# A change to a kernel

A Trainium2 kernel in raw Bass. Each change is traced through the code before it is run; then its result is given, and at the end why.

## The inputs

From the reference program:

~~~python
D_MODEL = 1024
BATCH = 1
SEQ = 512
DEPTH = 1
HG_HEADS = 4
HG_KDIM = 128
HG_VDIM = 128
HG_KWIDTH = HG_HEADS * HG_KDIM
HG_WIDTH = HG_HEADS * HG_VDIM
DA_HEADS = 4
DA_HEAD_DIM = 64
DA_WIDTH = DA_HEADS * 2 * DA_HEAD_DIM
MIX_WIDTH = HG_WIDTH + DA_WIDTH
IN_SIZES = (HG_KWIDTH, HG_KWIDTH, HG_WIDTH, HG_WIDTH, DA_WIDTH, DA_WIDTH, DA_WIDTH)
IN_WIDTH = sum(IN_SIZES)
D_FF = -(-8 * D_MODEL // (3 * 256)) * 256
CHUNK = 64
Q_BLOCK = 128
EPS = 1e-6
N_MOD = 6
HEAD_DIM = 64
NSA_HEADS = 8
NSA_KV_GROUPS = 2
NSA_REP = NSA_HEADS // NSA_KV_GROUPS
SB_HEADS = 8
CMP_BLOCK = 32
CMP_STRIDE = 16
CMP_HIDDEN = 2 * HEAD_DIM
SEL_BLOCK = 64
SEL_TOPK = 8
WINDOW = 512
SEL_Q_CHUNK = 64
D_FF_2 = -(-8 * D_MODEL // (3 * 256)) * 256
RMS_EPS = 1e-6
NEG_INF = -1e30
FORCE_PRIORITY = 1e4
ATTN_SCALE = 1.0 / math.sqrt(HEAD_DIM)
NSA_Q_DIM = NSA_HEADS * HEAD_DIM
NSA_KV_DIM = 6 * NSA_KV_GROUPS * HEAD_DIM
NSA_GATE_DIM = 3 * NSA_HEADS
SB_QKV_DIM = 3 * SB_HEADS * HEAD_DIM
def setup_inputs(seed=0):
    out = dict(first_inputs(seed))
    for name, value in second_inputs(seed + 1).items():
        if name != "x":
            out[name + "_2"] = value
    return out
def setup_inputs(seed=0):
    import zlib
    import numpy as np
    out = dict(_drawn_inputs(seed))
    spreads = {}
    factors = {'b_ada': 4.121,
     'norm1_w': 7.383,
     'hgrn_gnorm_w': 8.0,
     'diff_lambda_q1': 4.001,
     'diff_lambda_k1': 64.0,
     'diff_lambda_q2': 64.0,
     'diff_subln_w': 64.0,
     'norm2_w': 8.0,
     'cmp_pos_k_2': 200.0,
     'cmp_pos_v_2': 23.843,
     'diff_lambda_k2': 8.0}
    for name, (base, spread) in spreads.items():
        noise = np.random.default_rng([zlib.crc32(name.encode()), seed]).standard_normal(out[name].shape)
        drawn = base * np.exp(spread * noise) if base else spread * noise
        out[name] = __import__('jax').numpy.asarray(drawn.astype(out[name].dtype))
    for name, factor in factors.items():
        out[name] = (out[name] * factor).astype(out[name].dtype)
    return out
~~~

## The kernel

This version passes the check below. Parts that the changes do not touch are left out, as marked.

~~~python
from contextlib import ExitStack
import concourse.bass as bass
from concourse import mybir
F32 = mybir.dt.float32
F32R = mybir.dt.float32r
I32 = mybir.dt.int32
ALU = mybir.AluOpType
ACT = mybir.ActivationFunctionType
AX_X = mybir.AxisListType.X
ds = bass.ds
P = 128
T = 512
NT = T // P
D = 1024
KT = D // P
# ... lines 16 to 18 left out
NSA_H, GROUPS, REP, HD = 8, 2, 4, 64
# ... lines 20 to 30 left out
CLAMP, SQ_SCALE, SQ_BACK, SQ_OVER = 2.0 ** 64, 2.0 ** -34, 2.0 ** 68, 2.0 ** 60
B_ADA, NORM_A, NORM_B, NORM_F, LB, GNORM, SUBLN = 0, 48, 56, 64, 72, 80, 81
POS_K, POS_V = 72, 88
U1, H1, Y1 = 0, 1, 1
FRONT, FSLOTS, MSLOTS = 8, 8, 4
# ... lines 36 to 51 left out
def build(nc, t_in, out):
    PH, UNITS = plan()
    ctx = ExitStack()
    with ctx:
        base = 1280
        here = [base]
        def at(name, shape, dt=F32, where=None):
            n = 4
            for s in shape[1:]:
                n *= s
            off = here[0] if where is None else where
            if where is None:
                here[0] += (n + 31) // 32 * 32
            return nc.alloc_sbuf_tensor_at(name, shape, dt, offset=off)
        res = at("res", [P, KT, T])
        u_at = here[0]
        uh = at("uh", [P, KT, T], F32R)
        ul = at("ul", [P, KT, T], F32R)
# ... lines 70 to 76 left out
        ones = at("ones", [P, P])
        vt1 = at("vt1", [P, P])
        vt2 = at("vt2", [P, P])
        mod1 = at("mod1", [P, 48])
        mod2 = at("mod2", [P, 48])
        gain = at("gain", [P, 4, KT])
        lamv = at("lamv", [P, 4, HD])
        tiny = at("tiny", [P, 64])
        n_at = here[0]
        ssq = at("ssq", [P, T])
        sq = at("sq", [P, 2, T])
        rstd = at("rstd", [P, T])
        tn = at("tn", [P, 4, T])
        here[0] += 256
        r_at = here[0]
        K2 = 4 * T
# ... lines 93 to 98 stand in the diff
        fh = [at(f"fh{n}", [P, KT * P], F32R, where=w + 2 * K2) for n, w in enumerate(f_at)]
        p1 = at("p1", [P, 28, T], where=r_at)
        mixh = at("mixh", [P, KT, T], F32R, where=r_at + 28 * K2)
        mixl = at("mixl", [P, KT, T], F32R, where=r_at + 36 * K2)
        h_at = r_at + 28 * K2
# ... lines 104 to 178 left out
        lsc = tiny[:, 10:34]
        rv = tiny[:, 40:44]
        epst = tiny[:, 44:45]
        eps2, rcolr = tiny[:, 38:39], tiny[:, 34:38]
        std, rcol, stdr = tiny[:, 50:54], tiny[:, 54:58], tiny[:, 58:62]
        B = [ctx.enter_context(nc.psum_tensor(f"bank{i}", [P, T], F32)) for i in range(8)]
        def sem(name):
            return ctx.enter_context(nc.semaphore(name))
        x_in, vec_in, lam_in = [sem(f"x_in{j}") for j in range(NT)], sem("vec_in"), sem("lam_in")
# ... lines 188 to 194 stand in the diff
        w_in = [sem("w_in0"), sem("w_in1")]
        w_hi, w_split = sem("w_hi"), sem("w_split")
        unit_done = sem("unit_done")
        drain_a, drain_v = sem("drain_a"), sem("drain_v")
        sq_ok, ssq_ok = sem("sq_ok"), sem("ssq_ok")
        n_sum, n_std, n_col, n_rstd = sem("n_sum"), sem("n_std"), sem("n_col"), sem("n_rstd")
# ... lines 201 to 203 left out
        n_t, n_uh, n_ul = sem("n_t"), sem("n_uh"), sem("n_ul")
# ... lines 205 to 319 left out
        def _(sp):
            def load_unit(ph, i, c):
# ... lines 322 to 324 left out
                sp.wait_ge(w_split, u - 1)
                sp.dma_start(wraw[:, slot, 0:nk * P], src).then_inc(w_in[slot], 16)
            def load_mod(j):
                if j < 16 + MSLOTS:
                    sp.wait_ge(unit_done, FRONT + U1)
                else:
                    sp.wait_ge(mod_done, j - MSLOTS + 1)
                t = j % 48
                sp.dma_start(ada[:, j % MSLOTS, :], ADA[j // 48][t * P:(t + 1) * P, :]).then_inc(ada_in[j % MSLOTS], 16)
# ... lines 334 to 337 left out
            def load_front_mod(q):
                k, tile = q // 2, q // 2 + (0 if q % 2 else KT)
                if q >= FSLOTS:
                    sp.wait_ge(mod_done, q - FSLOTS + 1)
                sp.dma_start(ada0[:, q % FSLOTS, :], ADA[0][tile * P:(tile + 1) * P, :]).then_inc(ada0_in[q % FSLOTS], 16)
            def load_front_unit(n):
# ... lines 344 to 362 stand in the diff
                def body(i):
                    for c in range(ph.units):
                        load_unit(ph, i, c)
                        if isinstance(i, int):
# ... lines 367 to 372 left out
                else:
                    over(sp, name, body, peel=bool(tail))
# ... lines 375 to 384 left out
            def compress_weights():
                sp.wait_ge(n_rstd, 2)
                for n, (w1, w2) in enumerate((("cmp_w1_k_2", "cmp_w2_k_2"), ("cmp_w1_v_2", "cmp_w2_v_2"))):
                    sp.dma_start(w1c[:, n], t_in[w1][0].rearrange("(j p) h -> p j h", p=P)).then_inc(c_in, 16)
                    sp.dma_start(w2c[:, 2 * n, :], t_in[w2][0]).then_inc(c_in, 16)
# ... lines 390 to 402 left out
            for j in (0, 1, 2, 3):
                sp.wait_ge(o_row[j], 2)
                sp.dma_start(out[0, j * P:(j + 1) * P, :], outb[:, j, :]).then_inc(stored, 16)
            sp.wait_ge(stored, 16 * NT)
        @block.gpsimd
        def _(g):
# ... lines 409 to 421 left out
            def add_square(k, t):
                g.wait_ge(sq_ok, KT * (k - 1) + t + 1)
                if t == 1:
                    if k > 1:
                        g.wait_ge(n_sum, k - 1)
                    nc.gpsimd.tensor_tensor(ssq[:], sq[:, 0], sq[:, 1], ALU.add).then_inc(ssq_ok, 1)
                else:
                    g.wait_ge(ssq_ok, 6 * (k - 1) + t - 1)
                    nc.gpsimd.tensor_tensor(ssq[:], ssq[:], sq[:, t % 2], ALU.add).then_inc(ssq_ok, 1)
            def add_raw_square(t):
                g.wait_ge(sqr_ok, t + 1)
                if t == 1:
                    nc.gpsimd.tensor_tensor(ssr[:], sqr[:, 0], sqr[:, 1], ALU.add).then_inc(ssr_ok, 1)
                else:
                    g.wait_ge(ssr_ok, t - 1)
                    nc.gpsimd.tensor_tensor(ssr[:], ssr[:], sqr[:, t % 2], ALU.add).then_inc(ssr_ok, 1)
# ... lines 438 to 440 left out
            g.wait_ge(n_ul, KT)
# ... lines 442 to 455 left out
            g.wait_ge(n_ul, KT * 3)
            g.wait_ge(r_sum, 1)
            g.wait_ge(c_in, 64)
            for n, pos in enumerate((POS_K, POS_V)):
# ... lines 460 to 463 left out
                for level, k in enumerate((8, 4, 2, 1)):
                    g.wait_ge(c_pos, 5 * n + level + 1)
                    dst = wpos[:, 0:k] if k > 1 else wfin[:, n:n + 1]
                    nc.gpsimd.tensor_tensor(dst, wpos[:, 0:k], wpos[:, k:2 * k], ALU.add).then_inc(c_pos, 1)
# ... lines 468 to 493 left out
        def _(pe):
# ... lines 495 to 504 left out
            def passes_both(banks, slots, rh, rl, n_before):
                for k in range(KT):
                    pe.wait_ge(n_ul, n_before + k + 1)
# ... lines 508 to 585 left out
            def norm(k):
                pe.wait_ge(ssq_ok, 6 * k)
                for j in range(NT):
                    nc.tensor.matmul(B[4][:, j:j + 1], ssq[:, j * P:(j + 1) * P], ones[:, 0:1], start=(j == 0),
                                     stop=False, skip_group_check=True)
                pe.wait_ge(sq_ok, KT * k)
                for j in range(NT):
                    mm = nc.tensor.matmul(B[4][:, j:j + 1], sq[:, 1, j * P:(j + 1) * P], ones[:, 0:1], start=False,
                                          stop=(j == NT - 1), skip_group_check=True)
                mm.then_inc(n_sum, 1)
            def spread(bank, column, ready, n, signal):
                pe.wait_ge(ready, n)
                for j in range(NT):
                    mm = nc.tensor.transpose(bank[:, j * P:(j + 1) * P], column[:, j:j + 1].broadcast_to([P, P]),
# ... lines 600 to 609 stand in the diff
                nc.tensor.matmul(B[n][:], a[:, kk], uh[:, k, :], start=(k == 0), stop=False)
                nc.tensor.matmul(B[n][:], a[:, kk], ul[:, k, :], start=False, stop=False)
                mm = nc.tensor.matmul(B[n][:], b[:, kk], uh[:, k, :], start=False, stop=(k == KT - 1))
                if k == KT - 1:
                    mm.then_inc(unit_done, 1)
            for k in range(KT):
                begun = min(2 * k, FRONT)
# ... lines 617 to 623 stand in the diff
                for n in range(min(begun + 2, FRONT)):
                    front_tile(n, k)
            def a1_slot(p):
                ph = PH["a1"]
                for n, k in (divmod(x, KT) for x in range(SLOT_END[p - 1] if p else 0, SLOT_END[p])):
# ... lines 629 to 633 left out
                    nc.tensor.matmul(bank[:], a, uh[:, k, :], start=(k == 0), stop=False)
                    nc.tensor.matmul(bank[:], a, ul[:, k, :], start=False, stop=False)
                    mm = nc.tensor.matmul(bank[:], wl[:, slot, k * P:(k + 1) * P], uh[:, k, :], start=False,
# ... lines 637 to 639 left out
            for h in range(HEADS1):
                q, k, v = p1[:, h, :], p1[:, 4 + h, :], p1[:, 8 + h, :]
                pe.wait_ge(drain_a, max(FRONT, DRAINED[8 + h]))
# ... lines 643 to 793 left out
            out1_first(7)
            ph = PH["out1"]
            for t in range(KT):
                slot = take(ph, 0, t)
                if t < 3:
# ... lines 799 to 809 stand in the diff
                mm = nc.tensor.matmul(B[6][:, j:j + 1], ssr[:, j * P:(j + 1) * P], ones[:, 0:1], start=(j == 0),
                                      stop=(j == NT - 1), skip_group_check=True)
            mm.then_inc(r_sum, 1)
            simple("qa2", uh, ul, part=(0, 1))
            spread(B[6], rcolr, r_col, 1, r_rstd)
            pe.wait_ge(c_in, 64)
            pe.wait_ge(drain_a, PH["kc2"].a0 + 2)
            for n in range(2):
                for jj in range(16):
                    nc.tensor.matmul(B[4 + n][:, 0:GROUPS * NCMP].rearrange("p (g n) -> p g n", g=GROUPS),
                                     w1c[:, n, jj, :],
                                     kds[:, n, :, 2 * jj:2 * jj + CSTRIDE * (NCMP - 1) + 1:CSTRIDE],
                                     start=(jj == 0), stop=False, skip_group_check=True)
                pe.wait_ge(c_pos, 5 * n + 5)
                mm = nc.tensor.matmul(B[4 + n][:, CPAD * GROUPS:CPAD * GROUPS + 1], wfin[:, n, :], ones[:, 0:1],
                                      start=False, stop=True, skip_group_check=True)
                mm.then_inc(c_h, 1)
            simple("qa2", uh, ul, part=(1, 2))
# ... lines 828 to 907 left out
            def pair_output(m):
# ... lines 909 to 912 left out
                if first and br == 0:
                    for ab in range(2):
                        r = (2 * pair + ab) % REP
                        nc.tensor.matmul(B[0][64 * ab:64 * ab + 64, :], vc[CPAD * r:CPAD * (r + 1), pair // 2, :],
                                         wct[CPAD * r:CPAD * (r + 1), pair // 2, :], start=True, stop=False,
                                         skip_group_check=True)
# ... lines 919 to 972 left out
            for i in range(ph.iters):
                for c in range(4):
                    slot = take(ph, i, c)
                    if c < 2:
                        pe.wait_ge(drain_a, ph.a0 + max(0, 2 * i + c - 1))
                        passes(B[c], slot, KT, uh, ul, 0, True, True)
                    else:
                        pe.wait_ge(drain_v, ph.d0 + 2 * i + c - 3)
# ... lines 981 to 987 stand in the diff
            norm(4)
            pe.wait_ge(o_last, 1)
            for j in range(NT):
                mm = nc.tensor.transpose(B[5 + j % 2][:, j * P:(j + 1) * P],
# ... lines 992 to 994 left out
        def _(act):
            A = nc.scalar.activation
            def square(k, t, scale=SQ_ROOT):
# ... lines 998 to 1002 left out
                A(sq[:, t % 2], res[:, t, :], ACT.Square, scale=scale).then_inc(sq_ok, 1)
            def raw_square(t):
                if t >= 2:
                    act.wait_ge(ssr_ok, max(t - 2, 1))
                A(sqr[:, t % 2], res[:, t, :], ACT.Square, scale=SQ_ROOT).then_inc(sqr_ok, 1)
            def norm_std(k, bias=epst):
                act.wait_ge(n_sum, k)
                A(std, B[4][:, 0:NT], ACT.Sqrt, bias=bias).then_inc(n_std, 1)
            def norm_u(nu, shift):
                for t in range(KT):
                    act.wait_ge(n_t, KT * (nu - 1) + t + 1)
                    A(uh[:, t, :], tn[:, t % 4], ACT.Identity, bias=shift[:, t:t + 1]).then_inc(n_uh, 1)
# ... lines 1015 to 1029 left out
            def final_squares(k):
                ph = PH["down2"]
                for t in range(KT):
                    act.wait_ge(drain_v, ph.d0 + t + 1)
                    square(k, t)
                    if t < KT - 1:
                        if t >= 2:
                            act.wait_ge(o_t, t - 1)
                        A(resw[:, t % 2], res[:, t, :], ACT.Copy, scale=vt2[:, NORM_F + t:NORM_F + t + 1]).then_inc(o_n, 1)
                    if t:
                        act.wait_ge(o_t, t)
                        A(outb[:, :, (t - 1) * P:t * P], B[2 + (t - 1) % 2][:].rearrange("p (j f) -> p j f", j=NT),
                          ACT.Copy).then_inc(o_c, 1)
            def ffn(name, base):
                ph = PH[name]
                def body(i):
# ... lines 1046 to 1048 left out
                    A(hh[:, ds(i, 1), :].rearrange("p a t -> p (a t)"), hf[:, 0], ACT.Copy).then_inc(hh_ok, 1)
                over(act, name, body)
            act.wait_ge(c_land[0], 16)
            A(scb[:, 0, :], scb[:, 0, :], ACT.Silu).then_inc(c_silu, 1)
            nc.scalar.preload_act_table(ACT.Sqrt)
# ... lines 1054 to 1075 stand in the diff
                A(p1[:, TILES["a1"][n], :], B[(ph.u0 + n) % 2][:], ACT.Copy).then_inc(drain_a, 1)
            def log_decay(h):
                act.wait_ge(g_k, h + 1)
                A(ff[:], ff[:], ACT.Ln).then_inc(g_ln, 1)
            def exp_level(h, lv):
                act.wait_ge(g_x, 9 * h + lv + 1)
                if lv < 7:
                    m = LEVELS[lv]
                    xv = xx[:, lv % 2].rearrange("p (n c) -> p n c", c=2 * m)
                    A(xv[:, :, m:2 * m], xv[:, :, m:2 * m], ACT.Exp)
                    A(xv[:, :, 0:m], xv[:, :, 0:m], ACT.Exp, scale=-1.0).then_inc(g_e, 1)
                else:
                    src, dst = (bb[:], xx[:, 1]) if lv == 7 else (xx[:, 0], xx[:, 0])
                    A(dst, src, ACT.Exp).then_inc(g_e, 1)
# ... lines 1090 to 1092 left out
            for n, tile in enumerate(TILES["in1"]):
# ... lines 1094 to 1097 left out
                A(p1[:, tile, :], B[n][:], ACT.Sigmoid if 4 <= tile < 8 else ACT.Copy).then_inc(drain_a, 1)
                if n == 6:
                    exp_level(0, 0)
            for h in range(HEADS1):
                act.wait_ge(g_turn, 2 * h + 1)
                A(vtm[:], B[3][:], ACT.Copy).then_inc(g_turned, 1)
# ... lines 1104 to 1111 left out
                A(kht[:], B[3][:], ACT.Copy).then_inc(g_turned, 1)
                if h + 1 < HEADS1:
                    exp_level(h + 1, 0)
                else:
# ... lines 1116 to 1119 left out
                    A(scb[:, 1, :], scb[:, 1, :], ACT.Silu).then_inc(c_silu, 1)
                act.wait_ge(g_o, h + 1)
                A(p1[:, 8 + h, :], B[2][:], ACT.Copy)
                for c in range(NT):
                    if h or c:
                        act.wait_ge(ss_ok, 4 * h + c)
                    mm = A(junk[:, 0:P], B[2][:, c * P:(c + 1) * P], ACT.Square,
                           scale=SQ_SCALE, accum_out=ssh[:, 4 * h + c:4 * h + c + 1])
# ... lines 1128 to 1130 left out
            A(rsh[:, 0:16], ssh[:, 0:16], ACT.Sqrt, bias=epst, scale=SQ_BACK / P).then_inc(rs_ok, 1)
# ... lines 1132 to 1139 left out
            def da_taken(m):
# ... lines 1141 to 1144 left out
                A(wt1[m % 2][:, 0:ZLEN[i]], B[2 + m % 2][:, 0:ZLEN[i]], ACT.Copy).then_inc(wt_ok, 1)
# ... lines 1146 to 1151 left out
            for m in range(DA_TILES_N + 3):
                if m - 1 in HG_AT:
                    h = HG_AT[m - 1]
                    act.wait_ge(mx_f, h + 1)
                    A(mixh[:, h, :], p1[:, 12 + h, :], ACT.Copy).then_inc(mx_h, 1)
                if m >= 6 and m % NT == 2:
                    h = m // NT - 1
                    act.wait_ge(pv_ok, 4 * h + 4)
                    A(p1[:, 24 + h, :], B[0][:], ACT.Copy).then_inc(o_kept, 1)
                if m in V_AT:
                    h = V_AT[m]
                    act.wait_ge(v_turn, h + 1)
                    A(vd1[:, h % 2], spare(m)[:], ACT.Copy).then_inc(v_turned, 1)
# ... lines 1165 to 1170 left out
                if m < 12 and m % 2:
                    n = m // 2
                    act.wait_ge(unit_done, PH["da1"].u0 + n + 1 + U1)
                    A(p1[:, TILES["da1"][n], :], B[1][:], ACT.Copy).then_inc(drain_a, 1)
# ... lines 1175 to 1177 left out
            A(rsh[:, 16:32], ssh[:, 16:32], ACT.Sqrt, bias=epst, scale=SQ_BACK / P).then_inc(rs_ok, 1)
            for h in range(HEADS1):
                act.wait_ge(mx_f, HEADS1 + h + 1)
                A(mixh[:, HEADS1 + h, :], p1[:, 16 + h, :], ACT.Copy).then_inc(mx_h, 1)
# ... lines 1182 to 1185 left out
            A(wfs[:], wfs[:], ACT.Sqrt).then_inc(wf_ok, 1)
# ... lines 1187 to 1202 left out
            A(stdr, B[6][:, 0:NT], ACT.Sqrt, bias=epst).then_inc(r_std, 1)
            drain("qa2", qa, 0, ACT.Copy, part=(0, 1))
# ... lines 1205 to 1212 left out
            drain("qa2", qa, 0, ACT.Copy, part=(1, 2))
            act.wait_ge(c_kv, 1)
            A(kc[:], B[2][:, 0:GROUPS * CPAD].rearrange("p (g n) -> p g n", g=GROUPS), ACT.Copy).then_inc(c_kvc, 1)
            A(vc[:], B[3][:, 0:P].rearrange("p (g d) -> p g d", g=GROUPS), ACT.Copy).then_inc(c_kvc, 1)
# ... lines 1217 to 1242 left out
            A(zcf, zcf, ACT.Exp, scale=SCALE).then_inc(c_e, 1)
# ... lines 1244 to 1249 left out
            def fill_drain(m):
# ... lines 1251 to 1255 left out
                if ph.name == "b2":
                    A(qkvb[:, n, :], B[1][:], ACT.Copy).then_inc(drain_a, 1)
                else:
                    A(gs[:, n // 2 + 4 * (n % 2), :], B[1][:], ACT.Sigmoid).then_inc(drain_a, 1)
            def take_pair(m):
                act.wait_ge(a_pv, m + 1)
                A(mih[:, closes(m), :], B[0][:], ACT.Copy).then_inc(mh_ok, 1)
            def pair_taken(m):
# ... lines 1264 to 1266 left out
                for ab in range(2):
                    act.wait_ge(a_t, 2 * m + ab + 1)
                    A(wt2[2 * (m % 2) + ab][:, 0:ZLEN[i]], B[2 + ab][:, 0:ZLEN[i]], ACT.Copy).then_inc(a_wt, 1)
# ... lines 1270 to 1277 left out
            def pair_sigmoids(m):
                i, n = work(m)[2], m - NSA_TILES
                for ab in range(2):
# ... lines 1281 to 1284 left out
                    A(kp[2 * (m % 2) + ab][:, 0:ZLEN[i]], bank, ACT.Sigmoid, scale=-SCALE).then_inc(sb_s, 1)
                    act.wait_ge(a_t, 2 * (m - 3) + ab + 1)
                    A(zt[2 * (m % 3) + ab][:, 0:ZLEN[i]], bank, ACT.Sigmoid, scale=SCALE).then_inc(sb_s, 1)
            for m in range(ATT_TILES + 3):
# ... lines 1289 to 1299 left out
                if m == 0:
                    act.wait_ge(c_t, 1)
                    A(wct[:, 0], B[2][:], ACT.Copy)
                    A(wct[:, 1], B[3][:], ACT.Copy).then_inc(c_wt, 1)
                fill_drain(m)
            act.wait_ge(ml_ok, 8)
            for i in range(KT):
# ... lines 1307 to 1313 left out
                A(yh[:, i, :], yf[:, 0], ACT.Copy).then_inc(y_h, 1)
            nc.scalar.preload_act_table(ACT.Sqrt)
            residual_squares("out2", 3)
            norm_std(3)
            norm_u(3, mod2[:, 24:32])
            ffn("ff2", FT)
# ... lines 1320 to 1326 stand in the diff
                A(outb[:, j, 0:D - P], outb[:, j, 0:D - P], ACT.Copy, scale=rcol[:, j:j + 1]).then_inc(o_row[j], 1)
                A(outb[:, j, D - P:D], B[5 + j % 2][:, j * P:(j + 1) * P], ACT.Copy, scale=rcol[:, j:j + 1]).then_inc(o_row[j], 1)
        @block.vector
        def _(v):
            V = nc.vector
            seq = [0]
            def split(u, slot, landed=None, nk=KT):
                v.wait_ge(w_in[slot], 16 * (u // 2 + 1 - FRONT // 2) if landed is None else landed)
                if isinstance(u, int) and u < FRONT + 2:
                    v.wait_ge(unit_done, u - FRONT + 1 + U1)
# ... lines 1337 to 1341 left out
                V.tensor_tensor(wl[:, slot, 0:n], wraw[:, slot, 0:n], wh[:, slot, 0:n].bitcast(F32),
                                ALU.subtract).then_inc(w_split, 1)
# ... lines 1344 to 1346 left out
            def ahead(ph, i, c, nk=KT):
                uc = ph.u0 + c + 1
                landed = None if isinstance(i, int) else i * (8 * ph.units) + 16 * (uc // 2 + 1 - FRONT // 2)
                split(i * ph.units + uc, uc % 2, landed, nk)
            def modulation(j):
                m, t, slot = j // 48, j % 48, j % MSLOTS
                modt, vt = (mod1, vt1) if m == 0 else (mod2, vt2)
# ... lines 1354 to 1359 stand in the diff
                t, slot = q // 2 + (0 if q % 2 else KT), q % FSLOTS
                v.wait_ge(ada0_in[slot], 16 * (q // FSLOTS + 1))
                V.tensor_tensor_reduce(ada0[:, slot, :], ada0[:, slot, :], scb[:, 0, :], 1.0, vt1[:, t:t + 1],
                                       ALU.mult, ALU.add, mod1[:, t:t + 1]).then_inc(mod_done, 1)
            def front_rest(n):
                v.wait_ge(w_hi, n + 1)
                raw, hi, lo = ((wraw[:, n, :], wh[:, n, :], wl[:, n, :]) if n < 2
                               else (fraw[n - 2][:], fh[n - 2][:], fl[n - 2][:]))
                V.tensor_tensor(lo, raw, hi.bitcast(F32), ALU.subtract).then_inc(w_split, 1)
# ... lines 1369 to 1382 left out
            def add_residual(name, gates, skip_last=False):
                ph = PH[name]
                per = ph.units // 2
                def body(i, last=False):
                    for t in range(2):
# ... lines 1388 to 1396 left out
                        V.scalar_tensor_tensor(r, B[t][:], gcol, r, op0=ALU.mult, op1=ALU.add).then_inc(drain_v, 1)
# ... lines 1398 to 1407 left out
            def norm_rstd(k):
                v.wait_ge(n_std, k)
                V.reciprocal(rcol, std).then_inc(n_col, 1)
            def norm_u(nu, shift):
                v.wait_ge(gain_ok, nu)
                v.wait_ge(n_rstd, nu)
                for t in range(KT + 1):
                    if t < KT:
                        if KT * nu + t >= 4:
                            v.wait_ge(n_ul, KT * nu + t - 3)
                        V.scalar_tensor_tensor(tn[:, t % 4], res[:, t, :], gain[:, nu, t:t + 1], B[7][:],
                                               op0=ALU.mult, op1=ALU.mult).then_inc(n_t, 1)
                    if t:
                        s = t - 1
                        v.wait_ge(n_uh, KT * nu + s + 1)
                        V.scalar_tensor_tensor(ul[:, s, :], tn[:, s % 4], shift[:, s:s + 1],
                                               uh[:, s, :].bitcast(F32), op0=ALU.add,
                                               op1=ALU.subtract).then_inc(n_ul, 1)
            def gains(nu, modt, vt, norm_row, sc_col):
                V.scalar_tensor_tensor(gain[:, nu, :], modt[:, sc_col:sc_col + 8], 1.0,
                                       vt[:, norm_row:norm_row + 8], op0=ALU.add, op1=ALU.mult).then_inc(gain_ok, 1)
            def ffn(name, base):
                ph = PH[name]
                def body(i, begun=False):
# ... lines 1432 to 1438 left out
                    V.tensor_tensor(hl[:, ds(i, 1), :].rearrange("p a t -> p (a t)"), hf[:, 0],
                                    hh[:, ds(i, 1), :].rearrange("p a t -> p (a t)").bitcast(F32),
                                    ALU.subtract).then_inc(hl_ok, 1)
# ... lines 1442 to 1448 left out
            def link(ins):
                ins.then_inc(setup_v, 1)
                sv[0] += 1
                v.wait_ge(setup_v, sv[0])
# ... lines 1453 to 1466 left out
            def level_masks(levels):
                for lv in levels:
                    m = LEVELS[lv]
                    mlink(V.tensor_scalar(ge, xor, float(m), None, ALU.is_ge))
# ... lines 1471 to 1508 stand in the diff
                    link(V.tensor_tensor(lbs, lsc[:, 4:8], lsc[:, 16:20], ALU.mult))
                    link(V.tensor_scalar(oml, lbs, -1.0, 1.0, ALU.mult, ALU.add))
                    link(V.tensor_tensor(lsc[:, 22:23], lsc[:, 20:21], lsc[:, 21:22], ALU.subtract))
                    link(V.tensor_scalar(nlam, lsc[:, 22:23], LAMBDA_INIT, -1.0, ALU.add, ALU.mult))
            level_masks(range(5, 7))
# ... lines 1514 to 1516 left out
            def forget(h):
                fk = p1[:, 4 + h, :]
                v.wait_ge(drain_a, DRAINED[4 + h])
                V.tensor_scalar(ff[:], fk, oml[:, h:h + 1], lbs[:, h:h + 1], ALU.mult, ALU.add).then_inc(g_f, 1)
                v.wait_ge(g_f, h + 1)
                V.tensor_scalar(fk, ff[:], -1.0, 1.0, ALU.mult, ALU.add).then_inc(g_k, 1)
            def decay_sums(h):
                v.wait_ge(g_ln, h + 1)
                V.tensor_tensor_scan(bb[:], rmask[:], ff[:], 0.0, ALU.mult, ALU.add).then_inc(g_bb, 1)
                v.wait_ge(g_bb, h + 1)
            def exponents(lv):
# ... lines 1528 to 1531 left out
                V.tensor_tensor(xv, bv, ref, ALU.subtract).then_inc(g_x, 1)
# ... lines 1533 to 1537 left out
            for h in range(HEADS1):
# ... lines 1539 to 1582 left out
                V.tensor_tensor(xx[:, 0].rearrange("p (c t) -> p c t", c=NT),
                                bb[:].rearrange("p (c t) -> p c t", c=NT)[:, :, P - 1:P].broadcast_to([P, NT, P]),
                                bb[:].rearrange("p (c t) -> p c t", c=NT), ALU.subtract).then_inc(g_x, 2)
# ... lines 1586 to 1604 left out
                for c in (1, 2):
                    v.wait_ge(g_s, 3 * h + c)
                    V.scalar_tensor_tensor(st[:, c, :], st[:, c - 1, :], xx[:, 1, c * P + P - 1:c * P + P],
                                           B[3][:, c * P:(c + 1) * P], op0=ALU.mult, op1=ALU.add).then_inc(g_s, 1)
# ... lines 1609 to 1631 left out
            def da_weights(m):
# ... lines 1633 to 1639 left out
                V.scalar_tensor_tensor(b, a, r[:, 0:1], b, op0=ALU.mult, op1=ALU.add).then_inc(w_ok, 1)
# ... lines 1641 to 1668 left out
            def mix_rest(h):
                v.wait_ge(mx_h, h + 1)
                V.tensor_tensor(mixl[:, h, :], p1[:, 12 + h, :], mixh[:, h, :].bitcast(F32),
                                ALU.subtract).then_inc(mx_l, 1)
            def add_out1(ph, t, bank):
                v.wait_ge(unit_done, ph.u0 + t + 1 + U1)
                V.scalar_tensor_tensor(res[:, t, :], bank[:], mod1[:, 16 + t:17 + t], res[:, t, :],
                                       op0=ALU.mult, op1=ALU.add).then_inc(drain_v, 1)
# ... lines 1677 to 1761 left out
            V.reciprocal(rcolr, stdr).then_inc(r_col, 1)
# ... lines 1763 to 1770 left out
            for n in range(2):
# ... lines 1772 to 1774 left out
                V.tensor_scalar(hx[:, n], B[4 + n][:, 0:GROUPS * NCMP], hb[:, n:n + 1], None,
                                ALU.add).then_inc(c_hx, 1)
# ... lines 1777 to 1785 left out
            for b in range(2):
                ins = V.tensor_tensor(zc[:, :, b:NSA_H:2, :],
# ... lines 1788 to 1793 left out
            V.tensor_tensor(z3, z3, cmx.unsqueeze(2).broadcast_to([P, 32, CPAD]), ALU.subtract).then_inc(c_v, 1)
# ... lines 1795 to 1811 left out
            def rest_of_pair(pair):
                v.wait_ge(mh_ok, pair + 1)
                V.tensor_tensor(mil[:, pair, :], B[0][:], mih[:, pair, :].bitcast(F32),
                                ALU.subtract).then_inc(ml_ok, 1)
# ... lines 1816 to 1854 left out
            def pair_masked(m):
                i = work(m)[2]
                v.wait_ge(a_z, m + 1)
                for ab in range(2):
                    zd = B[4 + 2 * (m % 2) + ab][:, i * P:(i + 1) * P]
                    V.tensor_tensor(zd, zd, nst[:], ALU.add).then_inc(sb_m, 1)
# ... lines 1861 to 1892 left out
            def y_rest(i):
                v.wait_ge(y_h, i + 1)
                V.tensor_tensor(yl[:, i, :], yf[:, 0], yh[:, i, :].bitcast(F32), ALU.subtract).then_inc(y_l, 1)
            unit_after(PH["mergeA"], 0, 0)
            rest_of_pair(7)
            for i in range(KT):
# ... lines 1899 to 1912 left out
                V.tensor_tensor(yf[:, 0], ms[:, 0], ms[:, 1], ALU.add).then_inc(y_f, 1)
            y_rest(KT - 1)
            gains(3, mod2, vt2, NORM_B, 32)
# ... lines 1916 to 1921 left out
            add_residual("down2", mod2[:, 40:48], skip_last=True)
            k = KT - 1
            v.wait_ge(drain_v, PH["down2"].d0 + KT)
            v.wait_ge(o_t, k - 1)
# ... lines 1926 to 1932 stand in the diff
                V.tensor_scalar(outb[:, j, 0:D - P], outb[:, j, 0:D - P], rcol[:, j:j + 1], None,
                                ALU.mult).then_inc(o_row[j], 1)
                V.tensor_scalar(outb[:, j, D - P:D], B[5 + j % 2][:, j * P:(j + 1) * P], rcol[:, j:j + 1], None,
                                ALU.mult).then_inc(o_row[j], 1)
# ... lines 1937 to 1943 left out
def kernel(**inputs):
# ... lines 1945 to 1976 left out
    arrays, t_in = {}, {}
    for name, a in laid.items():
        a = _np.ascontiguousarray(a)
        arrays[f"in_{name}_dram"] = a
        t_in[name] = nc.dram_tensor(f"in_{name}_dram", a.shape, _mybir.dt.from_np(a.dtype), kind="ExternalInput").ap()
# ... lines 1982 to 1985 left out
~~~

## The check

Each version is built for the chip and then run in the instruction-level simulator with its race detector on. The run must end, and the outputs must be finite and agree with the reference within bounds. A version can fail by a data race, a semaphore race, a deadlock, NaN or inf, wrong values, a read of memory that it has not written, or a refusal by the build. The simulator fills memory that was never written with NaN and refuses most reads of bytes that still belong to an earlier tile. The race detector takes semaphore waits and drains, with what follows from them, as order. Queue order serves between TensorE's matmuls and transposes, except in the row-tile case below; on another engine it does not order a compute instruction's write after an earlier compute instruction's read, whatever the distance. It also counts as data races, when nothing orders them, two engines on one PSUM bank and 32-partition quadrant, reads included; two matmuls from different row tiles of one tiling mode into one bank and quadrant; and two Pool instructions in which different Q7 cores both read or both write the same 16 partitions, the cores being counted from each operand's start partition. A wait on an engine's compute instruction covers its earlier compute instructions. Most reads of SBUF or PSUM bytes last written under another tensor's name are refused, padding included.

## Change 1, to the kernel above

~~~diff
--- before.py
+++ after.py
@@ -93,6 +93,7 @@
         s_at = r_at + 44 * K2
         ada0 = at("ada0", [P, FSLOTS, D], where=r_at + 28 * K2)
         sqf = at("sqf", [P, 4, T], where=s_at)
+        xn = at("xn", [P, KT, T], where=r_at)
         f_at = [r_at + (10 + 4 * n) * K2 for n in range(4)] + [a_at, a_at + 4 * K2]
         fraw = [at(f"fraw{n}", [P, KT * P], where=w) for n, w in enumerate(f_at)]
         fl = [at(f"fl{n}", [P, KT * P], F32R, where=w) for n, w in enumerate(f_at)]
@@ -188,7 +189,8 @@
         c_land, c_silu = [sem("c_land0"), sem("c_land1")], sem("c_silu")
         f_in = [sem(f"f_in{n}") for n in range(FRONT)]
         ada0_in, ada_in = [sem(f"ada0_in{n}") for n in range(FSLOTS)], [sem(f"ada_in{n}") for n in range(MSLOTS)]
-        x_sq, x_sum, x_std, x_t, gain0_ok = sem("x_sq"), sem("x_sum"), sem("x_std"), sem("x_t"), sem("gain0_ok")
+        x_sq, x_add, x_sum, x_std, x_col = sem("x_sq"), sem("x_add"), sem("x_sum"), sem("x_std"), sem("x_col")
+        x_rstd, xn_ok, gain0_ok, x_t = sem("x_rstd"), sem("xn_ok"), sem("gain0_ok"), sem("x_t")
         mod_done = sem("mod_done")
         const_ok = sem("const_ok")
         setup_v, setup_a = sem("setup_v"), sem("setup_a")
@@ -344,19 +346,21 @@
                 src, nk = unit_source("in1", n // 2, n % 2, sp.snap)
                 sp.dma_start(wraw[:, n, :] if n < 2 else fraw[n - 2][:], src).then_inc(f_in[n], 16)
             sp.dma_start(scb[:, 0, :], t_in["c"].broadcast_to([P, D])).then_inc(c_land[0], 16)
+            sp.dma_start(vt1[:], t_in["vec_1"]).then_inc(vec_in, 16)
             for j in range(NT):
                 sp.dma_start(res[:, 2 * j:2 * j + 2, :],
                              t_in["x"].rearrange("(k p) t -> p k t", p=P)[:, 2 * j:2 * j + 2, :]).then_inc(x_in[j], 16)
-            sp.dma_start(vt1[:], t_in["vec_1"]).then_inc(vec_in, 16)
-            sp.dma_start(vt2[:], t_in["vec_2"]).then_inc(vec_in, 16)
-            sp.dma_start(lamv[:].rearrange("p a d -> p (a d)"),
-                         t_in["lam"].broadcast_to([P, 4 * HD])).then_inc(lam_in, 16)
             for k in range(KT):
                 load_front_mod(2 * k)
                 load_front_mod(2 * k + 1)
                 if k < FRONT // 2:
                     load_front_unit(2 * k)
                     load_front_unit(2 * k + 1)
+                if k == 1:
+                    sp.dma_start(lamv[:].rearrange("p a d -> p (a d)"),
+                                 t_in["lam"].broadcast_to([P, 4 * HD])).then_inc(lam_in, 16)
+                if k == 4:
+                    sp.dma_start(vt2[:], t_in["vec_2"]).then_inc(vec_in, 16)
             sp.dma_start(scb[:, 1, :], t_in["c_2"].broadcast_to([P, D])).then_inc(c_land[1], 16)
             def gemm(name, tail=None):
                 ph = PH[name]
@@ -600,10 +604,12 @@
                                              ident[:])
                 mm.then_inc(signal, 1)
             pe.wait_ge(const_ok, 5)
-            for k in range(KT):
-                pe.wait_ge(x_sq, k + 1)
-                mm = nc.tensor.matmul(B[7][:], ones[:], sqf[:, k % 4, :], start=(k == 0), stop=(k == KT - 1))
-                mm.then_inc(x_sum, 1)
+            pe.wait_ge(x_add, KT - 1)
+            for j in range(NT):
+                mm = nc.tensor.matmul(B[6][:, j:j + 1], ssq[:, j * P:(j + 1) * P], ones[:, 0:1], start=(j == 0),
+                                      stop=(j == NT - 1), skip_group_check=True)
+            mm.then_inc(x_sum, 1)
+            spread(B[7], rcol, x_col, 1, x_rstd)
             def front_tile(n, k):
                 a, b = (wh[:, n, :], wl[:, n, :]) if n < 2 else (fh[n - 2][:], fl[n - 2][:])
                 kk = slice(k * P, (k + 1) * P)
@@ -617,7 +623,7 @@
                 for n in range(begun, min(begun + 2, FRONT)):
                     pe.wait_ge(w_split, n + 1)
                     if n == 7:
-                        pe.wait_ge(x_std, 1)
+                        pe.wait_ge(xn_ok, KT)
                     for kk in range(k):
                         front_tile(n, kk)
                 pe.wait_ge(n_ul, k + 1)
@@ -799,11 +805,11 @@
                     pe.wait_ge(mx_f, HEADS1 + (3, 4, 2)[t])
                 passes(OUT1_BANKS[t], slot, NT, mixh, mixl, NT, t < 3, True, (mx_l, NT) if t == 0 else None)
             norm(1)
-            spread(B[7], rcol, n_col, 2, n_rstd)
+            spread(B[7], rcol, n_col, 1, n_rstd)
             ffn("ff1", KT, H1)
             down("down1", 0)
             norm(2)
-            spread(B[7], rcol, n_col, 3, n_rstd)
+            spread(B[7], rcol, n_col, 2, n_rstd)
             simple("kc2", uh, ul, 2 * KT)
             pe.wait_ge(ssr_ok, 7)
             for j in range(NT):
@@ -981,7 +987,7 @@
                         passes(B[c], slot, 4, mih, mil, 4 * (c - 2), True, True)
             out_proj("out2", yh, yl, (y_l, 0))
             norm(3)
-            spread(B[7], rcol, n_col, 4, n_rstd)
+            spread(B[7], rcol, n_col, 3, n_rstd)
             ffn("ff2", 3 * KT, H1 + FT)
             down("down2", FT, tiles_out=True)
             turn_out(KT - 2)
@@ -1054,22 +1060,29 @@
             for k in range(KT):
                 act.wait_ge(x_in[k // 2], 16)
                 if k >= 4:
-                    act.wait_ge(x_sum, k - 3)
+                    act.wait_ge(x_add, max(k - 4, 1))
                 A(sqf[:, k % 4, :], res[:, k, :], ACT.Square, scale=SQ_ROOT).then_inc(x_sq, 1)
-            act.wait_ge(x_sum, KT)
+            act.wait_ge(x_sum, 1)
             act.wait_ge(const_ok, 5)
-            A(rstd[:], B[7][:], ACT.Sqrt, bias=epst).then_inc(x_std, 1)
-            act.wait_ge(setup_v, 5)
-            A(lsc[:, 4:12], lsc[:, 4:12], ACT.Exp)
-            A(lsc[:, 20:22], lsc[:, 20:22], ACT.Exp).then_inc(setup_a, 1)
+            A(std, B[6][:, 0:NT], ACT.Sqrt, bias=epst).then_inc(x_std, 1)
             for k in range(KT):
+                if k == 2:
+                    act.wait_ge(setup_v, 5)
+                    A(lsc[:, 4:12], lsc[:, 4:12], ACT.Exp)
+                    A(lsc[:, 20:22], lsc[:, 20:22], ACT.Exp).then_inc(setup_a, 1)
                 for n in (2 * k, 2 * k + 1):
                     if n < FRONT:
                         act.wait_ge(f_in[n], 16)
                         A(wh[:, n, :] if n < 2 else fh[n - 2][:], wraw[:, n, :] if n < 2 else fraw[n - 2][:],
                           ACT.Copy).then_inc(w_hi, 1)
+                act.wait_ge(gain0_ok, k + 1)
+                act.wait_ge(xn_ok, k + 1)
+                if k >= 4:
+                    act.wait_ge(n_ul, k - 3)
+                A(tn[:, k % 4], xn[:, k, :], ACT.Identity, bias=mod1[:, k:k + 1],
+                  scale=gain[:, 0, k:k + 1]).then_inc(x_t, 1)
                 act.wait_ge(x_t, k + 1)
-                A(uh[:, k, :], tn[:, k % 4], ACT.Identity, bias=mod1[:, k:k + 1]).then_inc(n_uh, 1)
+                A(uh[:, k, :], tn[:, k % 4], ACT.Copy).then_inc(n_uh, 1)
             def a1_drain(n):
                 ph = PH["a1"]
                 act.wait_ge(unit_done, ph.u0 + n + 1 + U1)
@@ -1320,7 +1333,7 @@
             nc.scalar.preload_act_table(ACT.Sqrt)
             final_squares(4)
             norm_std(4)
-            act.wait_ge(n_col, 5)
+            act.wait_ge(n_col, 4)
             act.wait_ge(o_c, KT - 1)
             act.wait_ge(o_t, KT)
             for j in (1, 3):
@@ -1354,6 +1367,7 @@
                 v.wait_ge(ada_in[slot], 16 * ((j - 16) // MSLOTS + 1))
                 if j == 48:
                     v.wait_ge(c_silu, 2)
+                    v.wait_ge(vec_in, 32)
                 V.tensor_tensor_reduce(ada[:, slot, :], ada[:, slot, :], scb[:, m, :], 1.0, vt[:, t:t + 1],
                                        ALU.mult, ALU.add, modt[:, t:t + 1]).then_inc(mod_done, 1)
             def front_modulation(q):
@@ -1471,38 +1485,61 @@
                     mlink(V.tensor_scalar(lt, xor, float(2 * m), None, ALU.is_lt))
                     mlink(V.tensor_tensor(ge, ge, lt, ALU.mult))
                     mlink(V.tensor_tensor(lmask[:, lv, :], ge, gtm, ALU.mult))
-            l0, l1 = vt1[:, LB:LB + 4], vt1[:, LB + 4:LB + 8]
-            level_masks(range(5))
-            v.wait_ge(vec_in, 32)
-            link(V.tensor_tensor(lsc[:, 0:4], l0, l1, ALU.max))
-            link(V.tensor_tensor(lsc[:, 4:8], l0, lsc[:, 0:4], ALU.subtract))
-            link(V.tensor_tensor(lsc[:, 8:12], l1, lsc[:, 0:4], ALU.subtract))
-            v.wait_ge(lam_in, 16)
-            for m in range(2):
-                link(V.tensor_tensor_reduce(lamv[:, 2 * m, :], lamv[:, 2 * m, :], lamv[:, 2 * m + 1, :], 1.0, 0.0,
-                                            ALU.mult, ALU.add, lsc[:, 20 + m:21 + m]))
-            v.wait_ge(x_std, 1)
-            V.reciprocal(rstd[:], rstd[:]).then_inc(n_col, 1)
-            v.wait_ge(c_silu, 1)
-            v.wait_ge(n_col, 1)
-            for k in range(KT):
+            def add_x_square(k):
+                v.wait_ge(x_sq, k + 1)
+                if k == 1:
+                    V.tensor_tensor(ssq[:], sqf[:, 0, :], sqf[:, 1, :], ALU.add).then_inc(x_add, 1)
+                else:
+                    v.wait_ge(x_add, k - 1)
+                    V.tensor_tensor(ssq[:], ssq[:], sqf[:, k % 4, :], ALU.add).then_inc(x_add, 1)
+            def front_gain(k):
                 front_modulation(2 * k)
                 front_modulation(2 * k + 1)
                 v.wait_ge(mod_done, 2 * k + 2)
                 V.scalar_tensor_tensor(gain[:, 0, k:k + 1], mod1[:, KT + k:KT + k + 1], 1.0,
                                        vt1[:, NORM_A + k:NORM_A + k + 1], op0=ALU.add, op1=ALU.mult).then_inc(gain0_ok, 1)
-                v.wait_ge(gain0_ok, k + 1)
-                if k >= 4:
-                    v.wait_ge(n_ul, k - 3)
-                V.scalar_tensor_tensor(tn[:, k % 4], res[:, k, :], gain[:, 0, k:k + 1], rstd[:],
-                                       op0=ALU.mult, op1=ALU.mult).then_inc(x_t, 1)
+            def x_normed(k):
+                V.tensor_tensor(xn[:, k, :], res[:, k, :], B[7][:], ALU.mult).then_inc(xn_ok, 1)
+            def front_low(k):
+                v.wait_ge(n_uh, k + 1)
+                V.tensor_tensor(ul[:, k, :], tn[:, k % 4], uh[:, k, :].bitcast(F32), ALU.subtract).then_inc(n_ul, 1)
+            level_masks(range(5))
+            for k in range(1, KT):
+                add_x_square(k)
+            v.wait_ge(vec_in, 16)
+            v.wait_ge(c_silu, 1)
+            front_gain(0)
+            v.wait_ge(x_std, 1)
+            V.reciprocal(rcol, std).then_inc(x_col, 1)
+            front_rest(0)
+            v.wait_ge(x_rstd, 1)
+            x_normed(0)
+            front_rest(1)
+            front_low(0)
+            x_normed(1)
+            front_gain(1)
+            for k in range(1, KT):
+                if k < FRONT // 2:
+                    front_rest(2 * k)
+                    front_rest(2 * k + 1)
+                    front_low(k)
                 for n in (2 * k, 2 * k + 1):
-                    if n < FRONT:
-                        front_rest(n)
-                v.wait_ge(n_uh, k + 1)
-                V.scalar_tensor_tensor(ul[:, k, :], tn[:, k % 4], mod1[:, k:k + 1], uh[:, k, :].bitcast(F32),
-                                       op0=ALU.add, op1=ALU.subtract).then_inc(n_ul, 1)
-                if k == 4:
+                    if n < KT:
+                        x_normed(n)
+                if k + 1 < KT:
+                    front_gain(k + 1)
+                if k >= FRONT // 2:
+                    front_low(k)
+                if k == 1:
+                    l0, l1 = vt1[:, LB:LB + 4], vt1[:, LB + 4:LB + 8]
+                    link(V.tensor_tensor(lsc[:, 0:4], l0, l1, ALU.max))
+                    link(V.tensor_tensor(lsc[:, 4:8], l0, lsc[:, 0:4], ALU.subtract))
+                    link(V.tensor_tensor(lsc[:, 8:12], l1, lsc[:, 0:4], ALU.subtract))
+                    v.wait_ge(lam_in, 16)
+                    for m in range(2):
+                        link(V.tensor_tensor_reduce(lamv[:, 2 * m, :], lamv[:, 2 * m, :], lamv[:, 2 * m + 1, :], 1.0, 0.0,
+                                                    ALU.mult, ALU.add, lsc[:, 20 + m:21 + m]))
+                if k == 6:
                     v.wait_ge(setup_a, 1)
                     link(V.tensor_tensor(lsc[:, 12:16], lsc[:, 4:8], lsc[:, 8:12], ALU.add))
                     link(V.reciprocal(lsc[:, 16:20], lsc[:, 12:16]))
@@ -1926,7 +1963,7 @@
             V.tensor_scalar(resw[:, k % 2], res[:, k, :], vt2[:, NORM_F + k:NORM_F + k + 1], None,
                             ALU.mult).then_inc(o_last, 1)
             norm_rstd(4)
-            v.wait_ge(n_col, 5)
+            v.wait_ge(n_col, 4)
             v.wait_ge(o_t, KT)
             v.wait_ge(o_c, KT - 1)
             for j in (0, 2):
~~~

### Trace

1. The diff in order.
- New buffer `xn` [P,8,512] fp32 at `r_at`.
- New semaphores `x_add`, `x_col`, `x_rstd`, `xn_ok`; `x_sum`, `x_std` and `x_t` get new meanings.
- SP: `vt1` loads earlier; `lamv` moves to k=1 and `vt2` to k=4 of the front loop.
- PE: the sum of squares goes to B[6] columns from `ssq`; `spread` puts rstd into B[7]; tile 7 waits `xn_ok`; the `n_col` numbers of later norms drop by one.
- ACT: the `sqf` ring waits `x_add`; Sqrt goes B[6] to `std`; the Exps move to k=2; ACT now writes `tn` and then copies it to `uh`. The last `n_col` wait is 4.
- DVE: `modulation(48)` waits `vec_in` 32; the front is rewritten with adds, gains, `x_normed` and `front_low`; its last `n_col` wait is 4.

2. Does `xn` lie on live bytes? It takes 8*512*4 = 16384 bytes, which is 8 K2 with K2 = 2048. The range is `r_at` to `r_at + 8*K2`. `f_at[0]` starts at 10*K2, `ada0` covers 28 to 44 and `sqf` starts at 44. `p1` tiles 0 to 7 share the bytes. Their in1 drains wait on front units, whose last matmuls follow `pe.wait_ge(n_ul, k + 1)` at k=7. That follows `n_uh` 8, which ACT raises after its last read of `xn`, so the chain covers both engines' accesses. Declarations in the left-out lines 104 to 178 cannot be checked.

3. Is `vec_in` ambiguous, with two DMAs on it and a wait at 16? The Trainium skill's DMA page warns that two DMAs in flight on one semaphore let a partial count pass. SP issues `vt2` at k=4 after `load_front_mod(8)`, which has q=8 and waits `mod_done` 1. The first `mod_done` comes from `front_gain(0)`, which follows `v.wait_ge(vec_in, 16)` on DVE. The second DMA therefore starts only after that wait has passed. No mixing is possible.

4. Who covers `vt2` now? Its first printed DVE reader is `modulation(48)`, which gained `vec_in` 32. The Pool position sums wait `n_ul` 24, raised by the third norm; its gain needs mod2, so it comes after j=48. ACT's NORM_F read is later still. `vt1` readers follow the 16 wait.

5. The square ring. ACT at k=4 overwrites `sqf[0]`, read by the add k=1: it waits `max(0,1)` = 1. At k=5 it overwrites `sqf[1]`, also read by that add: 1. At k=6 slot 2 was read by add 2: wait 2. At k=7 slot 3: wait 3. DVE waits `x_sq` k+1, and `x_add` k-1 before accumulating on `ssq`. Seven adds give `x_add` 7, the value PE waits for. All eight squares are included.

6. The sum. Four matmuls write columns 0 to 3 of B[6], `start` only at j=0. By the skill's PSUM page this clears the bank's bits, and the later columns, whose bits are clear, overwrite. The result is [128,1] per block, with token in the partition. ACT reads it after `x_sum` 1, and PE does not touch B[6] again until after `x_col` 1, which follows the Sqrt through `x_std`. `std` and `rcol` are columns 50:54 and 54:58 of `tiny`, apart from `lsc` at 10:34. Is `ident` ready for this earlier `spread`? PE waits `const_ok` 5; the lines behind that count are left out.

7. Bank B[7]. DVE reads it in `x_normed` after `x_rstd`, raised by the last transpose. Front tile 7 begins at k=3 (begun=6) and waits `xn_ok` 8. Could that deadlock? `x_normed(6)` and `(7)` run in DVE's k=3 trip, after `front_rest(6)`, `front_rest(7)` and `front_low(3)`. Those need `w_hi` 8 and `n_uh` 4, which ACT gives in its own k=3 trip with `gain0_ok` 4 and `xn_ok` 4, both produced in DVE's k=1 and k=2 trips. Nothing there waits for PE beyond `x_rstd`, so there is no cycle.

8. The rest of the interlock. ACT k=0 needs `gain0_ok` 1 and `xn_ok` 1; `front_gain(0)` precedes the reciprocal, `x_normed(0)` follows `front_rest(0)`, which needs `w_hi` 1, given before ACT's waits. ACT k=1 needs gain 2 and xn 2: both come before the loop. ACT k=2 first waits `setup_v` 5; the three links plus two are in DVE's k=1 trip, whose earlier `front_low(1)` needs only ACT's k=1. `lam_in` comes from SP's k=1 trip. At k=6 DVE waits `setup_a` 1, raised at ACT k=2. Last trips: ACT k=7 needs gain 8, issued in DVE k=6 before `front_low(6)`; `ada0` reloads wait `mod_done` q-7, met in order, so q=14 needs 7 and is met by gain 3. Every wait has a supplier upstream.

9. `tn` ownership. ACT writes slot k%4, waits its own `x_t`, copies to `uh`; DVE reads both after `n_uh` k+1. Reuse at k=4 waits `n_ul` 1, which is `front_low(0)` and also covers ACT's copy. At k=7 it waits 4, the end of `front_low(3)`. In the next norm DVE's first `tn` write waits `n_ul` 8+0-3 = 5, covering k=4, the slot's last user. Bias `mod1` and scale `gain` are covered by `gain0_ok`, which follows `mod_done`.

10. Values. `xn*gain + shift` is formed once, and `ul = tn - uh` is the remainder of the same `tn`. The old form added the shift separately, so the result is equal up to rounding. The per-partition bias and scale operands are legal on ScalarE, and `x_normed` has one PSUM input.

11. `ssq` reuse. Pool's `add_square(1, 1)` waits `sq_ok` 2, from ACT after its `x_sum` wait, so PE's reads of `ssq` are finished. `rcol` is rewritten only after a later `n_std`, itself behind PE's front.

12. The `n_col` count. `norm_rstd(1..4)` gives 1 to 4; spreads wait 1, 2, 3 and the two final waits are 4. `n_rstd` keeps 1 to 3 because the front uses `x_rstd`. `norm_u(nu)` still matches.

13. Forecast: no printed line gives a failure. The riskiest new accesses are `x_normed` reading B[7] beside front tile 7, closed by `pe.wait_ge(xn_ok, KT)`, and the split `vec_in`, closed by `mod_done` at q=8. What remains is `xn` against unprinted tenants of `r_at`. The version should pass.

Verdict before the run: it passes the check (chance of passing: 82 in 100).

### Result

The version passed the check. It also gave the right result on a Trainium2 chip.

## Why change 1 passed

A near version deadlocked:

~~~text
DeadlockException: Deadlock detected!
simulate(): machine quiescent with 21 timeline(s) still parked — deadlock:
  core 0 I-2573: parked on SemWait { wait: SyncWait { sync_type: semaphore, id: 153, ant_name: Some("n_col"), wait_mode: sem_ge_imm, wait_value: Some(2), wait_reg: None }, receive_overhead_ns: 29 }
  core 0 I-358: parked on SemWait { wait: SyncWait { sync_type: semaphore, id: 145, ant_name: Some("w_split"), wait_mode: sem_ge_imm, wait_value: Some(47), wait_reg: None }, receive_overhead_ns: 0 }
[cut]
~~~

From that version to this one:

~~~diff
--- before.py
+++ after.py
@@ -806,9 +806,9 @@
                 passes(OUT1_BANKS[t], slot, NT, mixh, mixl, NT, t < 3, True, (mx_l, NT) if t == 0 else None)
             norm(1)
-            spread(B[7], rcol, n_col, 2, n_rstd)
+            spread(B[7], rcol, n_col, 1, n_rstd)
             ffn("ff1", KT, H1)
             down("down1", 0)
             norm(2)
-            spread(B[7], rcol, n_col, 3, n_rstd)
+            spread(B[7], rcol, n_col, 2, n_rstd)
             simple("kc2", uh, ul, 2 * KT)
             pe.wait_ge(ssr_ok, 7)
@@ -988,5 +988,5 @@
             out_proj("out2", yh, yl, (y_l, 0))
             norm(3)
-            spread(B[7], rcol, n_col, 4, n_rstd)
+            spread(B[7], rcol, n_col, 3, n_rstd)
             ffn("ff2", 3 * KT, H1 + FT)
             down("down2", FT, tiles_out=True)
@@ -1334,5 +1334,5 @@
             final_squares(4)
             norm_std(4)
-            act.wait_ge(n_col, 5)
+            act.wait_ge(n_col, 4)
             act.wait_ge(o_c, KT - 1)
             act.wait_ge(o_t, KT)
@@ -1368,4 +1368,5 @@
                 if j == 48:
                     v.wait_ge(c_silu, 2)
+                    v.wait_ge(vec_in, 32)
                 V.tensor_tensor_reduce(ada[:, slot, :], ada[:, slot, :], scb[:, m, :], 1.0, vt[:, t:t + 1],
                                        ALU.mult, ALU.add, modt[:, t:t + 1]).then_inc(mod_done, 1)
@@ -1963,5 +1964,5 @@
                             ALU.mult).then_inc(o_last, 1)
             norm_rstd(4)
-            v.wait_ge(n_col, 5)
+            v.wait_ge(n_col, 4)
             v.wait_ge(o_t, KT)
             v.wait_ge(o_c, KT - 1)
~~~

The change could most easily have broken at the reciprocal counts. The front used to raise `n_col` itself with `V.reciprocal(rstd[:], rstd[:]).then_inc(n_col, 1)`; its replacement, `V.reciprocal(rcol, std).then_inc(x_col, 1)`, raises `x_col` instead. In the printed code only `norm_rstd(k)` still raises `n_col`, reaching k at call k. This version therefore lowers the PE waits from 2, 3, 4 to 1, 2, 3, and the two final waits from 5 to 4.

The near version kept the old numbers. After `norm(1)`, `norm_rstd(1)` gives 1, but `spread(B[7], rcol, n_col, 2, n_rstd)` waits for 2. `n_rstd` then stays at 0, so DVE's `v.wait_ge(n_rstd, nu)` in `norm_u` holds, and the second increment lies beyond it. The message names that wait: `n_col` with value 2, instruction I-2573. The parked `w_split` 47 is likely SP's `sp.wait_ge(w_split, u - 1)`, a consequence.

The added `v.wait_ge(vec_in, 32)` plays no part in this message; its absence alone was not run. The rule comes from the code and the message: a semaphore wait needs enough increments that do not themselves depend on it. In the kernel before the change, the front's increment made 2 correct.

The trace in hindsight. Step 12 decided it: `norm_rstd` gives 1 to 4, the spreads wait 1, 2, 3 and both final waits 4, which is exactly where the near version failed. Recounted: `xn` takes 16384 bytes, q=14 needs `mod_done` 7, and the first new `tn` write waits `n_ul` 5. Step 2 rested on unprinted declarations and drains, step 4 partly on the unprinted gain for the third norm, step 6 on the lines behind `const_ok` 5. The simulator pass settles, for the simulator, the doubt over other tenants of `r_at` and over `ident`; the chip run gave the right result as well.

To carry over. When a change moves one producer from a shared counting semaphore to a new one, recount every later wait on the old semaphore, on every engine, against the increments that remain.
